# A change to a kernel

A Trainium2 kernel in raw Bass. Each change is traced through the code before it is run; then its result is given, and at the end why.

## The inputs

From the reference program:

~~~python
D_MODEL = 1024
BATCH = 1
SEQ = 512
DEPTH = 2
DEC_BATCH = 8
DEC_SEQ = 4
PAST_LEN = 4096
PAGE_SIZE = 128
N_HEADS = 4
HEAD_K = 128
HEAD_V = 128
MIX_K = N_HEADS * HEAD_K
MIX_V = N_HEADS * HEAD_V
CONV_W = 4
CONV_DIM = 2 * MIX_K + MIX_V
CHUNK = 64
N_BRANCH = 3
D_FF = -(-8 * D_MODEL // (3 * 256)) * 256
ROPE_BASE = 10000.0
EPS = 1e-6
F_TINY = 1e-30
_SPLITS = (('gdn_q', MIX_K), ('gdn_k', MIX_K), ('gdn_v', MIX_V), ('gdn_z', MIX_V),
           ('gdn_a', N_HEADS), ('gdn_b', N_HEADS),
           ('ret_q', MIX_K), ('ret_k', MIX_K), ('ret_v', MIX_V), ('ret_g', MIX_V),
           ('hg_q', MIX_K), ('hg_f', MIX_K), ('hg_i', MIX_V), ('hg_g', MIX_V),
           ('merge', N_BRANCH * D_MODEL))
N_IN = sum(s for _, s in _SPLITS)
kernel_name = 'hybrid_gdn_retnet_hgrn2_gated_merge_step'
_drawn_inputs = setup_inputs
def setup_inputs(seed: int = 0) -> dict:
    key = jax.random.key(seed)
    ks = jax.random.split(key, 32)
    f32 = jnp.float32
    def nrm(k, shape, s):
        return jax.random.normal(k, shape, f32) * s
    return {
        'x_prompt': nrm(ks[0], (BATCH, SEQ, D_MODEL), 1.0),
        'x_sample': nrm(ks[1], (DEC_BATCH, DEC_SEQ, D_MODEL), 1.0),
        'state_gdn': nrm(ks[2], (DEPTH, DEC_BATCH, N_HEADS, HEAD_K, HEAD_V), 0.1),
        'state_gdn_conv': nrm(ks[3], (DEPTH, DEC_BATCH, CONV_W - 1, CONV_DIM), 1.0),
        'state_ret': nrm(ks[4], (DEPTH, DEC_BATCH, N_HEADS, HEAD_K, HEAD_V), 0.1),
        'state_hgrn': nrm(ks[5], (DEPTH, DEC_BATCH, N_HEADS, HEAD_K, HEAD_V), 0.1),
        'c_prompt': nrm(ks[6], (BATCH, D_MODEL), 1.0),
        'c_sample': nrm(ks[7], (DEC_BATCH, D_MODEL), 1.0),
        'w_in': nrm(ks[8], (DEPTH, D_MODEL, N_IN), D_MODEL ** -0.5),
        'conv_w': nrm(ks[9], (DEPTH, CONV_W, CONV_DIM), CONV_W ** -0.5),
        'gdn_a_log': jnp.log(jax.random.uniform(ks[10], (DEPTH, N_HEADS), f32, 1.0, 16.0)),
        'gdn_dt_bias': nrm(ks[11], (DEPTH, N_HEADS), 0.1),
        'gdn_norm': 1.0 + nrm(ks[12], (DEPTH, HEAD_V), 0.02),
        'hgrn_lb': nrm(ks[13], (DEPTH, MIX_K), 0.5),
        'hgrn_norm': 1.0 + nrm(ks[14], (DEPTH, HEAD_V), 0.02),
        'w_branch': nrm(ks[15], (DEPTH, N_BRANCH, MIX_V, D_MODEL), MIX_V ** -0.5),
        'w_out': nrm(ks[16], (DEPTH, D_MODEL, D_MODEL), D_MODEL ** -0.5),
        'w_ada': nrm(ks[17], (DEPTH, D_MODEL, 6 * D_MODEL), 0.5 * D_MODEL ** -0.5),
        'b_ada': nrm(ks[18], (DEPTH, 6 * D_MODEL), 0.01),
        'norm_mix': 1.0 + nrm(ks[19], (DEPTH, D_MODEL), 0.02),
        'norm_ffn': 1.0 + nrm(ks[20], (DEPTH, D_MODEL), 0.02),
        'w_gate_up': nrm(ks[21], (DEPTH, D_MODEL, 2 * D_FF), D_MODEL ** -0.5),
        'w_down': nrm(ks[22], (DEPTH, D_FF, D_MODEL), D_FF ** -0.5),
        'final_norm': 1.0 + nrm(ks[23], (D_MODEL,), 0.02),
    }
def setup_inputs(seed=0):
    import zlib
    import numpy as np
    out = dict(_drawn_inputs(seed))
    spreads = {}
    factors = {'gdn_dt_bias': 4.085,
     'gdn_norm': 30.067,
     'hgrn_norm': 25.355,
     'norm_ffn': 7.09,
     'final_norm': 8.391}
    for name, (base, spread) in spreads.items():
        noise = np.random.default_rng([zlib.crc32(name.encode()), seed]).standard_normal(out[name].shape)
        drawn = base * np.exp(spread * noise) if base else spread * noise
        out[name] = __import__('jax').numpy.asarray(drawn.astype(out[name].dtype))
    for name, factor in factors.items():
        out[name] = (out[name] * factor).astype(out[name].dtype)
    return out
~~~

## The kernel

This version passes the check below. Parts that the changes do not touch are left out, as marked.

~~~python
from contextlib import ExitStack
import numpy as np
import concourse.bass as bass
from concourse import mybir
F32 = mybir.dt.float32
F32R = mybir.dt.float32r
U32 = mybir.dt.uint32
ALU = mybir.AluOpType
ACT = mybir.ActivationFunctionType
P = 128
D = 1024
DEPTH = 2
SEQ = 512
NS, LS = 8, 4
# ... lines 15 to 20 left out
KD = D // P
HALF, PH, SH = 272, 256, 16
T = 2 * HALF
NCH = SEQ // P
SW = NS * LS
LEVELS = 7
S_LEVELS = 2
KF = 11
NCQ = 12
NJ = 1 + NS
BLK = H * P
LEVEL_FILL = (2, 1, 1)
GATE_TURN = 10
P_CONV = 0
P_NMIX = P_CONV + NCQ * CONV_W
P_NFFN = P_NMIX + KD
P_BADA = P_NFFN + KD
P_GNORM = P_BADA + 6 * KD
P_HNORM = P_GNORM + 1
P_ALOG = P_HNORM + 1
# ... lines 41 to 46 left out
C_SIN = C_COS + T
C_DRET = C_SIN + T
C_IRET = C_DRET + H * P
C_DRETS = C_IRET + H * P
C_END = C_DRETS + H * SW
C_ENDS = C_END + H
C_INCL = C_ENDS + H
C_INCLS = C_INCL + P
# ... lines 55 to 61 stand in the diff
def constants():
    f = np.float32
    c = np.zeros((P, C_ALL), f)
    c[:, C_ID:C_ID + P] = np.eye(P)
# ... lines 66 to 87 left out
    reset = np.ones(T)
# ... lines 89 to 92 left out
    c[:, C_INCL:C_INCLS] = s <= t
    c[:SW, C_INCLS:C_SEQ] = ((s <= t) & (s // LS == t // LS))[:SW, :SW]
    c[:, C_SEQ:C_HOT] = s // LS == np.arange(NS)
    for i in range(8):
# ... lines 97 to 102 stand in the diff
    def __init__(self, eng, own):
        self.eng, self.own, self.n = eng, own, {}
    def next(self, sem, n=1):
        self.n[sem] = self.n.get(sem, 0) + n
        self.eng.wait_ge(sem, self.n[sem])
# ... lines 108 to 111 left out
    def link(self, ins):
        self.n[self.own] = self.n.get(self.own, 0) + 1
        ins.then_inc(self.own, 1)
    def settle(self):
        self.eng.wait_ge(self.own, self.n[self.own])
def stream():
    tiles, slabs = [], []
# ... lines 119 to 124 left out
    def block(name, table, first, count):
        for i in range(count):
# ... lines 127 to 155 left out
for at, (name, _, _) in enumerate(TILES):
    BASE.setdefault(name, at)
# ... lines 158 to 165 left out
class Feed:
    def __init__(self, first):
        self.tile, self.step = first, 0
    def take(self, n, limit):
        while n and self.tile < limit:
            at = self.tile, self.step
# ... lines 172 to 175 left out
            yield at
# ... lines 177 to 184 left out
def trunk(nc, consts_in, x_in, c_in, params_in, fnorm_in, lb_in, conv_in, w_first, w_ret, w_hg, w_merge, w_out,
          w_gu, w_dn, w_ada_first, w_ada, s_gdn, s_ret, s_hg, y_out, gdn_p, conv_out, ret_p, hg_p, gdn_s, ret_s, hg_s):
    ctx = ExitStack()
    def sb(name, shape, dt=F32):
        return ctx.enter_context(nc.sbuf_tensor(name, shape, dt))
    sems = {}
    def sig(name):
        if name not in sems:
            sems[name] = ctx.enter_context(nc.semaphore(name))
        return sems[name]
    X = sb("x", [P, KD, T])
    HH = sb("h_hi_lo", [P, 2, KD, T], F32R)
    raw = sb("w_raw", [P, 2, D])
    whl = sb("w_hi_lo", [P, 2, 2, D], F32R)
    C = sb("consts", [P, C_W])
    PR = sb("params", [P, P_W])
# ... lines 201 to 207 stand in the diff
    SCT = sb("gated_sample", [P, SW])
    SCG = sb("scale_gain", [P, KD, NJ])
    SMP = sb("sample_cols", [P, 16, SW])
    RWO = sb("rows", [P, T])
    WORK = sb("work", [P, T])
    with ExitStack() as plain:
        BR = plain.enter_context(nc.sbuf_tensor("tiles", [P, 32 * T], F32))
        R = plain.enter_context(nc.sbuf_tensor("scratch", [P, 16 * T], F32))
    with ExitStack() as split:
        AH = split.enter_context(nc.sbuf_tensor("ffn_hi_lo", [P, 2, KF, T], F32R))
        split.enter_context(nc.sbuf_tensor("between", [P, 18 * T], F32))
        OH = split.enter_context(nc.sbuf_tensor("o_hi_lo", [P, 2, H, T], F32R))
    GP = ctx.enter_context(nc.psum_tensor("gemm_psum", [P, 4, 512], F32))
    B = ctx.enter_context(nc.psum_tensor("mix_psum", [P, 4, 512], F32))
    brt = BR[:, :].rearrange("p (i t) -> p i t", t=T)
    X_flat = X[:, :, :].rearrange("p k t -> p (k t)")
    S8 = X_flat[:, 0:H * NS * P].rearrange("p (h b v) -> p h b v", h=H, b=NS)
    MG = R[:, 0:KD * T].rearrange("p (i t) -> p i t", t=T)
# ... lines 226 to 234 left out
    def cols(c):
        o = c // 2 * HALF + c % 2 * P
        return slice(o, o + P)
    def even(ap, m):
        return ap.rearrange("p i (n u t) -> p i n u t", u=2, t=m)[:, :, :, 0, :]
    def odd(ap, m):
# ... lines 241 to 248 stand in the diff
    onec = MISC[:, 3:4]
    EGE = MISC[:, 16:16 + 2 * H].rearrange("p (c h) -> p c h", c=2)
    def heads(mem, o, w):
        return mem[:, o:o + H * w].rearrange("p (h t) -> p h t", h=H)
    XPW = 3 + SEQ + NS * (3 + LS)
    COW = XPW - 3
    XP = [R[:, i * XPW:(i + 1) * XPW] for i in range(2)]
    CO = [R[:, (2 + i) * XPW:(3 + i) * XPW] for i in range(2)]
    o = 4 * XPW
    sq_l2 = [R[:, o + i * T:o + (i + 1) * T] for i in range(2)]
    A1, A2 = R[0:H, o + 2 * T:o + 3 * T], R[0:H, o + 3 * T:o + 4 * T]
    RESET = R[:, o + 4 * T:o + 5 * T]
    ABROW = R[0:64, o + 5 * T:o + 6 * T]
    o = 7680
    ROW = R[:, o:o + T]
    ROWS = R[:, o + T:o + T + SW]
    o += T + SW
    COL = R[:, o:o + 60].rearrange("p (c j) -> p c j", c=5)
    CE = R[:, o + 60:o + 120].rearrange("p (c j) -> p c j", c=5)
    CONV1 = R[:, o + 120:o + 120 + NCQ * 27].rearrange("p (i j) -> p i j", i=NCQ)
    CONV0 = brt[:, 31, 0:NCQ * NS * 3].rearrange("p (i j) -> p i j", i=NCQ)
    GQ, GK, GV, GZ = 0, 4, 8, 12
    RQ, RK, RV, RG = 16, 20, 24, 28
    KK, HQ, HF, HV, HG = 0, 4, 8, 12, 16
    order = ("bgk", "kend", "v", "sc", "a", "t", "u", "x")
    sets = []
    for p in range(2):
        t = {n: heads(R, p * 3840 + i * BLK, P if n != "x" else 64) for i, n in enumerate(order)}
        t.update(eg=t["u"], dt=t["t"], w=t["a"], uv=t["t"])
# ... lines 278 to 280 left out
    small = {n: heads(R, i * NAR, SW) for i, n in enumerate(names)}
    o = len(names) * NAR
    for i, n in enumerate(("bgk", "kend", "v")):
        small[n] = heads(R, o + i * BLK, P)
    def pair_of(name):
        a = names.index(name) * NAR
        return R[:, a:a + 2 * NAR].rearrange("p (u h t) -> p u h t", u=2, h=H)
    US = small["bgk"][0:SW]
    rsets = [{"kend": heads(BR, 8 * T + p * 2 * BLK, P), "sc": heads(BR, 8 * T + (2 * p + 1) * BLK, P)} for p in range(2)]
    def compact(tile):
        o = tile * T
        return {"sc": heads(BR, o, SW), "kend": heads(BR, o + NAR, P), "v": heads(BR, o + NAR + BLK, P)}
    rsm, hsm = compact(20), compact(24)
    HSC = BR[:, 20 * T:20 * T + NCH * BLK].rearrange("p (c h t) -> p c h t", c=NCH, h=H)
    UM = [[BR[:, (first + 2 * j) * T:(first + 2 * j) * T + NS * P].rearrange("p (b v) -> p b v", b=NS) for j in range(2)]
# ... lines 296 to 299 left out
    sq_m = [brt[:, 20, :], WORK[:, :]]
    RSTD = RWO[:, :]
    YP = [brt[:, 21, :], brt[:, 22, :]]
    TN = brt[:, 23:31, :]
# ... lines 304 to 313 stand in the diff
        name, i = source
        if name in ("first", "ret", "hg", "out"):
            return [({"first": w_first, "ret": w_ret, "hg": w_hg, "out": w_out}[name][l, i], 0)]
        m = int(name[-1])
# ... lines 318 to 332 left out
    free = [sig(f"bank_{i}_free") for i in range(4)]
    own = {e: sig(f"{e}_steps") for e in ("vector", "scalar", "gpsimd", "tensor")}
    def gp(tile, p0=0, p1=P):
        return GP[p0:p1, tile % 2 * 2:tile % 2 * 2 + 2, 0:HALF]
    def bank4(b, w=P, parts=P, inner=P):
        return B[0:parts, b, 0:H * w].rearrange("p (h t) -> p h t", h=H)[:, :, 0:inner]
# ... lines 339 to 343 left out
        return S_LEVELS if c == NCH else LEVELS
    def hg_bank(lv, half):
        return 2 * half + lv % 2
    with nc.Block() as block:
# ... lines 348 to 354 stand in the diff
            for s in ("consts_landed", "x_landed", "fnorm_landed"):
                sp.wait_ge(sig(s), 16)
# ... lines 357 to 369 stand in the diff
            dve.wait_ge(sig("lb_landed"), 16)
            top, tot = MISC[:, 8:8 + H], MISC[:, 12:12 + H]
            k.settle()
# ... lines 373 to 402 left out
    with nc.Fori(0, DEPTH) as l:
        with nc.Block() as block:
            @block.sync
            def _(sp):
                k = Counts(sp, None)
                sp.dma_start(PR[:, :], params_in[l]).then_inc(sig("params_landed"), 16)
                for i in range(4):
                    sp.dma_start(ada_group[i], w_ada_first[l, i]).then_inc(sig(f"ada_group_landed_{i}"), 16)
                sp.dma_start(CONV0[:, :, :], conv_in[l]).then_inc(sig("conv_landed"), 16)
                sp.dma_start(y_out[:, :, :], X[:, :, :]).then_inc(sig("stored_x"), 16)
                feed = Feed(ROWS_END)
                at = [0]
                def load_slabs(upto):
                    while at[0] < min(upto, len(SLABS)):
                        n = at[0]
                        at[0] += 1
                        words = SLABS[n][1] * P
                        if n >= 2:
                            sp.wait_ge(split_done, n - 1)
                        for src, o in load_parts(l, n):
                            sp.dma_start(raw[:, n % 2, o:o + src.shape[-1]], src).then_inc(landed[n % 2], 16)
# ... lines 424 to 428 left out
                def load_states(n):
                    if n == 0:
                        sp.wait_ge(sig("stored_x"), 16)
                        sp.wait_ge(sig("modulation_ready"), 1)
                    else:
                        sp.wait_ge(sig("stored_sample"), 16 * H * n)
                    for h in range(H):
                        sp.dma_start(S8[:, h], (s_gdn, s_ret, s_hg)[n][l, :, h].rearrange("b k v -> k b v")
                                     ).then_inc(sig("states_landed"), 16)
                def store_prompt(n):
                    k.next(sig("prompt_state_done"))
                    sp.dma_start((gdn_p, ret_p, hg_p)[n][l].rearrange("h k v -> k h v"), ST[:, :, :]
                                 ).then_inc(sig("stored_prompt"), 16)
                def store_states(n):
                    for h in range(H):
                        k.next(sig("sample_state_done"))
                        sp.dma_start((gdn_s, ret_s, hg_s)[n][l, :, h].rearrange("b k v -> k b v"), S8[:, h]
                                     ).then_inc(sig("stored_sample"), 16)
                def load_ada(j):
                    s = j % ADA_SLOTS
                    if j >= ADA_SLOTS:
                        sp.wait_ge(sig("ada_used"), j - ADA_SLOTS + 1)
                    sp.dma_start(ada_slot[s], w_ada[l, j]).then_inc(sig(f"ada_landed_{s}"), 16)
                load_slabs(3)
                sp.wait_ge(sig("ada_turned"), 1)
                sp.dma_start(RESET, consts_in[:, C_RESET:C_RESET + T]).then_inc(sig("reset_landed"), 16)
                for j in range(ADA_SLOTS):
                    load_ada(j)
                load_states(0)
                ada = ADA_SLOTS
                for n in range(CONV_END):
                    load_slabs(n + 4)
                    for _ in ADA_STEPS if n else ():
                        if ada < 4 * KD:
                            load_ada(ada)
                            ada += 1
                feed.tile = CONV_END
                fill(KD, Z_END)
                sp.wait_ge(sig("conv_saved"), 1)
                sp.dma_start(conv_out[l], CONV1[:, :, :]).then_inc(sig("stored_conv"), 16)
# ... lines 469 to 481 left out
                sp.wait_ge(sig("stored_sample"), 16 * H * 3)
                sp.dma_start(X[:, :, :], y_out[:, :, :]).then_inc(sig("x_back"), 16)
                drain(len(TILES))
                sp.wait_ge(sig("stored_conv"), 16)
                sp.wait_ge(sig("stored_prompt"), 16 * 3)
# ... lines 487 to 498 left out
            def _(pe):
                k = Counts(pe, own["tensor"])
                pe.nop().then_inc(sig("square_slot_free"), 2)
                def acquire(b):
                    k.next(free[b])
                def k_tile(tile, step, fresh=None):
# ... lines 505 to 514 left out
                    for p, (a, b) in enumerate(((0, 0), (0, 1), (1, 0))):
                        for h in range(2):
                            mm = pe.matmul(GP[:, 2 * (tile % 2) + h, 0:HALF], whl[:, n % 2, a, j * P:(j + 1) * P],
                                           rhs[:, b, step, h * HALF:(h + 1) * HALF],
                                           start=step == 0 and p == 0, stop=last and p == 2)
                    if j == kt - 1:
                        mm.then_inc(slab_done, 1)
# ... lines 522 to 525 left out
                def drain(limit, fresh=None, count=0):
# ... lines 527 to 531 left out
                def per_head(bank, product, done=None):
                    acquire(bank)
                    for h in range(H):
                        mm = product(h)
                    mm.then_inc(done or full[bank], 1)
# ... lines 537 to 542 left out
                def square_sum(i, count, lhs, rows, sq):
# ... lines 544 to 547 left out
                    for h in range(2):
                        mm = pe.matmul(B[0:rows, h, 0:HALF], lhs, sq[i % 2][:, h * HALF:(h + 1) * HALF],
                                       start=i == 0, stop=i == count - 1)
                    mm.then_inc(sig("square_slot_free"), 1)
# ... lines 552 to 557 left out
                def out_and_state(b0, qg, sc, kend, val):
                    acquire(b0)
                    for h in range(H):
                        pe.matmul(hcol(b0, P, h), ST[:, h, :], qg[h], start=True, stop=False)
                        mm = pe.matmul(hcol(b0, P, h), val[h], sc[:, h, :], start=False, stop=True)
                    mm.then_inc(full[b0], 1)
                    per_head(b0 + 1, lambda h: pe.matmul(hcol(b0 + 1, P, h), kend[h], val[h], start=True, stop=True))
                def sample_outputs(n):
# ... lines 566 to 568 left out
                    if n == 0:
                        both = B[:, 1, 0:2 * H * SW].rearrange("p (u h t) -> p u h t", u=2, h=H)
                        wq = pair_of("w")
                        def u_and_q(h):
                            pe.matmul(both[:, :, h, :], val[:, h, :], pair_of("u")[0:SW, :, h, :], start=True,
                                      stop=False, skip_group_check=True)
                            for b in range(NS):
                                at = slice(b * LS, (b + 1) * LS)
                                mm = pe.matmul(both[:, :, h, at], S8[:, h, b, :], wq[:, :, h, at],
                                               start=False, stop=b == NS - 1, skip_group_check=True)
                            return mm
# ... lines 580 to 582 left out
                        per_head(1, lambda h: pe.transpose(B[0:SW, 1, h * P:(h + 1) * P], t["ut"][:, h, :], ident))
                        fill(2, RG_END)
                        k.peek(free[1])
# ... lines 586 to 588 left out
                    def with_state(h):
                        pe.matmul(hcol(2, SW, h), val[:, h, :], t["sc"][0:SW, h, :], start=True, stop=False,
                                  skip_group_check=True)
                        for b in range(NS):
                            at = slice(b * LS, (b + 1) * LS)
                            mm = pe.matmul(hcol(2, SW, h)[:, at], S8[:, h, b, :], SMP[:, h, at], start=False,
                                           stop=b == NS - 1, skip_group_check=True)
                        return mm
                    per_head(2, with_state)
                def sample_states(n, h, limit):
                    ke = (small, rsm, hsm)[n]["kend"]
                    k.next(sig("masked_values"))
                    for half in range(2):
                        acquire(2 + half)
                        pe.matmul(B[:, 2 + half, :], ke[0:SW, h, :], UM[n][h % 2][0:SW, 4 * half:4 * half + 4, :],
                                  start=True, stop=True).then_inc(full[2 + half], 1)
                        fill(1, limit)
                def out_norm(n, limit):
                    if n == 1:
                        k.next(sig("outputs_ready"))
                        for i in range(H):
                            for h in range(2):
                                b = 2 * (i % 2) + h
                                acquire(b)
                                pe.matmul(B[:, b, 0:HALF], ones, brt[:, RQ + i, h * HALF:(h + 1) * HALF],
# ... lines 614 to 619 left out
                        sample_states(n, h, limit)
                    k.next(sig("rows_ready"))
                    for i in range(H):
                        spread(i, i)
# ... lines 624 to 642 stand in the diff
                    j = ada[0]
# ... lines 644 to 668 stand in the diff
                k.next(sig("rows_ready"))
                for at, i in enumerate((4, 5, 6, 7, 0, 1, 2, 3)):
                    spread(i, at)
                    fill(1, Z_END)
# ... lines 673 to 676 left out
                def gdn_gates(c):
                    w, t, b0 = gdn_parts(c)
                    rows = ROWS if c == NCH else ROW[:, cols(c)]
                    for bank, p0, m in ((b0, 0, P), (b0 + 1, 32, w)):
                        per_head(bank, lambda h: pe.matmul(hcol(bank, w, h, m), sel[p0:p0 + H, h, 0:m],
                                                           rows[p0:p0 + H, :], start=True, stop=True))
                def gdn_products(c, against):
                    w, t, b0 = gdn_parts(c)
                    kk, r = tiles_of(c, GK, 4), tiles_of(c, *against)
                    per_head(b0, lambda h: pe.matmul(hcol(b0, w, h, w), kk[h], r[h], start=True, stop=True))
                def gdn_level(chunks, lv, limit):
                    m = 1 << lv
                    parts = [(c,) + gdn_parts(c) for c in chunks]
                    def columns(bank, w, h):
                        return B[0:w, bank, h * w // 2:(h + 1) * w // 2].rearrange("p (n t) -> p n t", t=m)
                    for c, w, t, b0 in parts:
                        if lv == 0:
                            k.next(sig(f"decayed_keys_{c % 2}"))
                        else:
                            k.peek(free[b0 + 1])
                        per_head(b0, lambda h: pe.matmul(
                            columns(b0, w, h), t["a"][0:w, h, :],
                            even((ident[0:w, 0:w].unsqueeze(1) if lv == 0 else t["t"][0:w, h:h + 1, :]), m)[:, 0],
                            start=True, stop=True))
                    fill(LEVEL_FILL[0], limit)
                    if lv:
                        for c, w, t, b0 in parts:
                            k.peek(free[b0])
# ... lines 705 to 708 left out
                    for c, w, t, b0 in parts:
                        if lv:
                            k.peek(free[b0 + 1])
                        per_head(b0, lambda h: pe.transpose(hcol(b0, w, h, w), t["t"][0:w, h, :], ident[0:w, 0:w]))
                    fill(LEVEL_FILL[2], limit)
                def gdn_finish(c, limit):
# ... lines 715 to 725 left out
                    for h in range(H):
                        pe.matmul(hcol(b0 + 1, P, h), t["u"][:, h, :], t["v"][:, h, :], start=True, stop=False)
                        mm = pe.matmul(hcol(b0 + 1, P, h), t["w"][:, h, :], ST[:, h, :], start=False, stop=True)
                    mm.then_inc(full[b0 + 1], 1)
# ... lines 730 to 773 left out
                def ret_scores(c):
                    w, t, b0 = ret_parts(c)
                    kk, q = tiles_of(c, RK, 4), tiles_of(c, RQ, 0)
# ... lines 777 to 804 left out
                def hg_level(lv, half):
                    m = 1 << lv
                    k.next(sig(f"hg_factors_{half}"))
                    bank = hg_bank(lv, half)
                    acquire(bank)
                    for j in range(2):
                        at = cols(2 * half + j)
                        for h in range(H):
                            o = (j * H + h) * 64
                            mm = pe.matmul(B[:, bank, o:o + 64].rearrange("p (n t) -> p n t", t=m), brt[:, KK + h, at],
                                           odd(brt[:, HQ + h:HQ + h + 1, at], m)[:, 0], start=True, stop=True)
                    mm.then_inc(full[bank], 1)
# ... lines 817 to 873 left out
                drain(BASE["silu0"], sig("h_ready"), KD)
# ... lines 875 to 877 left out
                for h in range(2):
                    mm = pe.matmul(B[:, h, 0:HALF], ones, sq_m[0][:, h * HALF:(h + 1) * HALF], start=True, stop=True)
                mm.then_inc(sig("x_sums"), 1)
                drain(BASE["down0"], sig("h_ready"), KD)
# ... lines 882 to 885 left out
            def _(dve):
                k = Counts(dve, own["vector"])
                def release(*banks):
                    k.settle()
                    for b in banks:
                        dve.nop().then_inc(free[b], 1)
                def say(name):
                    k.settle()
                    dve.nop().then_inc(sig(name), 1)
# ... lines 895 to 907 left out
                def modulate(shift, scale, gain):
# ... lines 909 to 930 left out
                    for i in range(KD):
                        k.settle()
                        if i + 1 < KD:
                            if i:
                                dve.wait_ge(sig("h_ready"), h_base[0] + i)
                            whole(i + 1)
                        k.next(sig("h_hi"))
                        dve.tensor_tensor(prompt(HH[:, 1, i, :]), prompt(YP[i % 2]), prompt(HH[:, 0, i, :]).bitcast(F32),
                                          ALU.subtract).then_inc(sig("h_ready"), 1)
                    h_base[0] += KD
                h_base = [0]
                def add_gated(tile, gate, squares=False):
# ... lines 943 to 954 left out
                    dve.nop().then_inc(buf_free[tile % 2], 1)
# ... lines 956 to 970 left out
                def forget(tile):
                    i = TILES[tile][1]
                    wait_evacuated(tile)
                    f, kk = brt[:, HF + i, :], brt[:, KK + i, :]
# ... lines 975 to 979 left out
                def branch(tile, n):
# ... lines 981 to 988 left out
                    dve.nop().then_inc(buf_free[tile % 2], 1)
# ... lines 990 to 1007 left out
                for b in range(4):
                    dve.nop().then_inc(free[b], 1)
                dve.nop().then_inc(sig("rope_slot_free"), 2)
                dve.nop().then_inc(sig("merge_slot_free"), 2)
# ... lines 1012 to 1126 left out
                def update_state(decay, c, bank):
# ... lines 1128 to 1132 left out
                    dve.nop().then_inc(sig("prompt_state_done" if c == NCH - 1 else "state_ready"), 1)
# ... lines 1134 to 1150 left out
                def sample_states(n, h, limit):
                    if h == 0:
                        k.next(sig("states_landed"), 16 * H)
                    for half, bank in enumerate((2, 3)):
                        k.next(full[bank])
                        if n == 1:
                            at = S8[:, h, 4 * half:4 * half + 4, :].rearrange("p b v -> p (b v)")
# ... lines 1158 to 1168 left out
                def out_norm(n, limit):
# ... lines 1170 to 1192 left out
                    for i in range(H):
# ... lines 1194 to 1197 left out
                        dve.nop().then_inc(sig("o_value"), 1)
# ... lines 1199 to 1252 left out
                def gdn_columns(c, lv):
# ... lines 1254 to 1259 left out
                    if lv:
                        ins.then_inc(free[b0], 1)
                    else:
# ... lines 1263 to 1265 left out
                        dve.tensor_tensor(te, te, x.unsqueeze(3), ALU.add).then_inc(free[b0], 1)
                    k.skip(full[b0])
                def gdn_add(c, lv):
# ... lines 1269 to 1272 left out
                    dve.tensor_tensor(te, te, B[0:w, b0 + 1, 0:H * hw].rearrange("p (h n t) -> p h n t", h=H, t=m),
                                      ALU.add).then_inc(free[b0 + 1], 1)
# ... lines 1275 to 1337 left out
                def ret_scores(c):
                    w, t, b0 = ret_parts(c)
                    q = SMP[:, 0:H, :] if c == NCH else brt[:, RQ:RQ + H, cols(c)]
                    at = C_DRETS if c == NCH else C_DRET
# ... lines 1342 to 1382 left out
                def place_level(sc, bank, w, n, lv):
# ... lines 1384 to 1386 left out
                    dve.copy_predicated(odd(sc, m), bc(keep.unsqueeze(1), data.shape), data).then_inc(free[bank], 1)
                def hg():
                    q, kk, ff = (brt[:, i:i + H, :] for i in (HQ, KK, HF))
# ... lines 1390 to 1396 left out
                    for half in range(2):
                        for c in (2 * half, 2 * half + 1):
                            k.next(full[c])
                            dve.tensor_tensor(HSC[:, c], bank4(c), bc(ident.unsqueeze(1), [P, H, P]), ALU.mult
                                              ).then_inc(free[c], 1)
# ... lines 1402 to 1405 left out
                    for lv in range(LEVELS):
                        for half in range(2):
                            bank = hg_bank(lv, half)
# ... lines 1409 to 1415 left out
                    dve.tensor_tensor(hsm["sc"][0:SW], bank4(0, SW, SW, SW), bc(ident[0:SW, 0:SW].unsqueeze(1), [SW, H, SW]),
                                      ALU.mult).then_inc(free[0], 1)
# ... lines 1418 to 1442 left out
                def low_merged(i):
                    k.next(sig("m_hi"))
                    dve.tensor_tensor(HH[:, 1, i, :], MG[:, i, :], HH[:, 0, i, :].bitcast(F32), ALU.subtract
                                      ).then_inc(sig("h_ready"), 1)
# ... lines 1447 to 1461 left out
                dve.nop().then_inc(sig("ffn_slot_free"), 1)
                for f in range(2):
                    if f:
                        dve.wait_ge(slab_done, last_slab(BASE["silu1"] - 1) + 1)
                    for i in range(KF):
# ... lines 1467 to 1471 left out
                        dve.nop().then_inc(buf_free[tile % 2], 1)
                        dve.nop().then_inc(sig("ffn_slot_free"), 1)
# ... lines 1474 to 1480 left out
            def _(act):
                k = Counts(act, own["scalar"])
                def f(out, in_, func, **kw):
                    return act.activation(out, in_, func, **kw)
# ... lines 1485 to 1501 left out
                def evacuate(tile):
                    name, i, _ = TILES[tile]
                    if name == "rope":
# ... lines 1505 to 1507 left out
                        f(halves(tmp[0:64, :]), gp(tile, 64, P), ACT.Copy)
                        f(halves(tmp[64:P, :]), gp(tile, 0, 64), ACT.Copy).then_inc(sig("swapped"), 1)
                    elif name == "ret_v":
                        take(tile, brt[:, RV + i, :], ACT.Copy)
                    elif name == "gdn_z":
                        take(tile, brt[:, GZ + i, :], ACT.Silu)
                    elif name == "ret_g":
                        take(tile, brt[:, RG + i, :], ACT.Silu)
# ... lines 1516 to 1524 left out
                    elif name == "hg_v":
                        take(tile, brt[:, HV + i, :], ACT.Copy)
                    elif name == "hg_q":
                        take(tile, brt[:, HQ + i, :], ACT.Copy)
# ... lines 1529 to 1543 left out
                act.wait_ge(sig("params_landed"), 16)
                f(neg_a, PR[0:H, P_ALOG:P_ALOG + 1], ACT.Exp).then_inc(sig("a_exp"), 1)
                for i in range(KD):
                    square(X[:, i, :], sq_m[i % 2])
# ... lines 1548 to 1554 stand in the diff
                    i, xp = n - 1, XP[n % 2]
                    xs = xp[:, 3 + SEQ:].rearrange("p (b t) -> p b t", b=NS)
                    if n > 2:
                        act.wait_ge(sig("conv_done"), n - 2)
                    wait_tile(n)
                    f(halves(xp[:, 3:3 + SEQ]), gp(n)[:, :, 0:PH], ACT.Copy)
                    f(xs[:, :, 3:].rearrange("p (a b) t -> p a b t", a=2), by_seq(gp(n)[:, :, PH:HALF]), ACT.Copy
                      ).then_inc(buf_free[n % 2], 1)
                    f(xs[:, :, 0:3], CONV0[:, i, :].rearrange("p (b t) -> p b t", b=NS), ACT.Copy
# ... lines 1564 to 1566 left out
                    f(c1[:, 0:3], xp[:, SEQ:SEQ + 3], ACT.Copy)
                    ins = f(c1[:, 3:].rearrange("p (b t) -> p b t", b=NS), xs[:, :, 4:7], ACT.Copy)
# ... lines 1569 to 1573 left out
                def conv_output(n):
# ... lines 1575 to 1577 left out
                    f(prompt(tile), halves(co[:, 0:SEQ]), ACT.Silu)
                    for a in range(2):
                        ins = f(sample(tile)[:, a].rearrange("p (b t) -> p b t", t=LS), conv_samples(co, a), ACT.Silu)
                    ins.then_inc(sig("conv_slot_free"), 1)
# ... lines 1582 to 1590 stand in the diff
                        k.next(sig("gate_args"))
                        k.link(f(A2, A2, ACT.Exp))
                        k.settle()
                        f(A2, A2, ACT.Ln, bias=onec[0:H, :])
# ... lines 1595 to 1616 left out
                def gdn_level(chunks, lv, limit):
# ... lines 1618 to 1624 left out
                    for c in chunks:
                        w, t, b0 = gdn_parts(c)
                        filled(b0)
                        f(t["u"][0:w], bank4(b0, w, w, w), ACT.Copy).then_inc(free[b0], 1)
                    fill(LEVEL_FILL[2], limit)
                def masked_values(n, h):
# ... lines 1631 to 1633 left out
                    for b in range(NS):
                        ins = f(UM[n][h % 2][0:SW, b, :], val[:, h, :], ACT.Copy, scale=C[0:SW, C_SEQ + b:C_SEQ + b + 1])
                    ins.then_inc(sig("masked_values"), 1)
                def sample_outputs(n, limit):
                    if n == 0:
# ... lines 1639 to 1641 left out
                        act.nop().then_inc(free[1], 1)
                        act.nop().then_inc(sig("ut_copied"), 1)
# ... lines 1644 to 1647 left out
                def gdn_finish(c, limit):
                    w, t, b0 = gdn_parts(c)
                    filled(b0)
                    f(t["w"], bank4(b0, w, P, w), ACT.Copy, scale=-1.0).then_inc(free[b0], 1)
# ... lines 1652 to 1656 left out
                    f(t["uv"], bank4(b0 + 1), ACT.Copy).then_inc(free[b0 + 1], 1)
# ... lines 1658 to 1660 left out
                def outputs(c, bank, first):
                    filled(bank)
                    f(brt[:, first:first + H, cols(c)], bank4(bank), ACT.Copy).then_inc(free[bank], 1)
# ... lines 1664 to 1697 left out
                def out_norm(n, limit):
# ... lines 1699 to 1712 left out
                    for i in range(H):
                        k.next(sig("o_value"))
                        f(OH[:, 0, i, :], brt[:, (GZ, RG, HG)[n] + i, :], ACT.Copy).then_inc(sig("o_hi"), 1)
# ... lines 1716 to 1721 left out
                def ret():
                    fill(2, M0_END)
                    def turn(c):
# ... lines 1725 to 1728 left out
                        f(v, bank4(b0 + 1, P, w), ACT.Copy).then_inc(free[b0 + 1], 1)
# ... lines 1730 to 1747 left out
                def hg():
# ... lines 1749 to 1752 left out
                    for c in range(NCH):
                        k.next(sig("values_turned"))
                        f(brt[:, HV:HV + H, cols(c)], bank4(c), ACT.Copy).then_inc(free[c], 1)
# ... lines 1756 to 1760 left out
                    for c in range(NCH):
                        k.next(sig("keys_turned"))
                        f(brt[:, KK:KK + H, cols(c)], bank4(c), ACT.Copy).then_inc(free[c], 1)
# ... lines 1764 to 1766 left out
                    f(hsm["v"][0:SW], bank4(1, P, SW), ACT.Copy).then_inc(free[1], 1)
                    for c in range(NCH):
# ... lines 1769 to 1772 left out
                        elif c == 2:
                            k.next(sig("keys_turned"))
                            f(hsm["kend"][0:SW], bank4(1, P, SW), ACT.Copy).then_inc(free[1], 1)
# ... lines 1776 to 1787 left out
                for i in range(KD):
                    k.next(sig("merged"))
                    f(HH[:, 0, i, :], MG[:, i, :], ACT.Copy).then_inc(sig("m_hi"), 1)
                k.next(sig("x_sums"))
                f(halves(RSTD), B[:, 0:2, 0:HALF], ACT.Sqrt, scale=1.0 / D, bias=epsc).then_inc(sig("root_ready"), 1)
# ... lines 1793 to 1798 left out
    with nc.Block() as block:
# ... lines 1800 to 1809 left out
        def _(pe):
            for i in range(KD):
                pe.wait_ge(sig("square_ready"), i + 1)
                for h in range(2):
                    mm = pe.matmul(B[:, h, 0:HALF], ones, sq_m[i % 2][:, h * HALF:(h + 1) * HALF],
                                   start=i == 0, stop=i == KD - 1)
                mm.then_inc(sig("square_slot_free"), 1)
# ... lines 1817 to 1826 left out
        def _(sp):
            for i in range(KD):
                sp.wait_ge(sig("y_ready"), i + 1)
                sp.dma_start(y_out[:, i, :], X[:, i, :]).then_inc(sig("stored_y"), 16)
            sp.wait_ge(sig("stored_y"), 16 * KD)
# ... lines 1832 to 1906 left out
~~~

## The check

Each version is built for the chip and then run in the instruction-level simulator with its race detector on. The run must end, and the outputs must be finite and agree with the reference within bounds. A version can fail by a data race, a semaphore race, a deadlock, NaN or inf, wrong values, a read of memory that it has not written, or a refusal by the build. The simulator fills memory that was never written with NaN and refuses most reads of bytes that still belong to an earlier tile.

## Change 1, to the kernel above

~~~diff
--- before.py
+++ after.py
@@ -55,7 +55,8 @@
 C_SEQ = C_INCLS + SW
 C_HOT = C_SEQ + NS
 C_SEL = C_HOT + 64
-C_ONE = C_SEL + 8 * P
+C_JOIN = C_SEL + 8 * P
+C_ONE = C_JOIN + 16
 C_W = C_ONE + P
 C_RESET = C_W
 C_ALL = C_RESET + T
@@ -97,6 +98,8 @@
         c[:, C_HOT + 8 * i + i] = 1
         c[i, C_SEL + i * P:C_SEL + (i + 1) * P] = 1
         c[32 + i, C_SEL + i * P:C_SEL + (i + 1) * P] = 1
+    for j in range(NJ):
+        c[j::32, C_JOIN + j] = 1
     c[:, C_ONE:C_W] = 1
     return c
 class Counts:
@@ -201,7 +204,7 @@
     MOD = sb("mod", [P, 6 * KD, NJ])
     LB = sb("lb", [P, DEPTH, H])
     LBC = sb("lb_layer", [P, 2, H])
-    CS = sb("silu_c", [P, KD, NJ])
+    CS = sb("silu_c", [P, KD, 32])
     ST = sb("state", [P, H, P])
     FN = sb("final_norm", [P, KD])
     MISC = sb("misc", [P, 64])
@@ -241,8 +244,9 @@
         return ap.rearrange("p i (n u t) -> p i n u t", u=2, t=m)[:, :, :, 1, :]
     ident = C[:, C_ID:C_ID + P]
     hot = C[:, C_HOT:C_SEL].rearrange("p (i j) -> p i j", i=8)
-    sel = C[:, C_SEL:C_ONE].rearrange("p (i j) -> p i j", i=8)
+    sel = C[:, C_SEL:C_JOIN].rearrange("p (i j) -> p i j", i=8)
     ones = C[:, C_ONE:C_W]
+    join = C[:, C_JOIN:C_JOIN + NJ]
     keys_by_query = C[:, C_UP:C_COS].bitcast(U32).rearrange("p (l t) -> p l t", l=LEVELS)
     neg_a = MISC[0:H, 1:2]
     epsc = MISC[:, 2:3]
@@ -304,10 +308,13 @@
     YS = WORK[:, 0:KD * SW].rearrange("p (a i t) -> p a i t", a=2, i=KD)
     ADG = 4
     ada_group = [BR[:, 0:ADG * D], BR[:, ADG * D:2 * ADG * D], R[:, 0:ADG * D], R[:, ADG * D:2 * ADG * D]]
-    ADR = BR[0:NJ, 16 * T:16 * T + 2 * D]
-    ADA_SLOTS = 4
+    ADR = BR[:, 16 * T:16 * T + 2 * D]
+    ADA_SLOTS = 8
     ada_slot = [BR[:, 12 * T + i * D:12 * T + (i + 1) * D] for i in range(ADA_SLOTS)]
-    ADA_STEPS = (1, 4, 6)
+    ada_part = [R[:, 6624 + i * 512:7136 + i * 512] for i in range(2)]
+    ADA_STEPS = (3, 5, 6)
+    ADA_LOT = len(ADA_STEPS)
+    ADA_LOTS = -(-4 * KD // ADA_LOT)
     PAIRS = ((0, 1), (2, 3))
     def load_parts(l, n):
         source, kt = SLABS[n]
@@ -348,7 +355,7 @@
         @block.sync
         def _(sp):
             sp.dma_start(LB[:, :, :], lb_in[:, :, :]).then_inc(sig("lb_landed"), 16)
-            sp.dma_start(CS[:, :, :], c_in[:, :, :]).then_inc(sig("c_landed"), 16)
+            sp.dma_start(SCG[:, :, :], c_in[:, :, :]).then_inc(sig("c_landed"), 16)
             sp.dma_start(FN[:, :], fnorm_in[:, :]).then_inc(sig("fnorm_landed"), 16)
             sp.dma_start(C[:, :], consts_in[:, 0:C_W]).then_inc(sig("consts_landed"), 16)
             sp.dma_start(X[:, :, :], x_in[:, :, :]).then_inc(sig("x_landed"), 16)
@@ -357,13 +364,14 @@
         @block.scalar
         def _(act):
             act.wait_ge(sig("c_landed"), 16)
-            act.activation(CS[:, :, :], CS[:, :, :], ACT.Silu)
+            act.activation(CS[:, :, 0:NJ], SCG[:, :, :], ACT.Silu)
             act.wait_ge(sig("lb_shifted"), 1)
             act.activation(LB[:, :, :], LB[:, :, :], ACT.Exp).then_inc(sig("lb_exp"), 1)
         @block.vector
         def _(dve):
             k = Counts(dve, own["vector"])
             k.link(dve.memset(MISC[:, :], 0.0))
+            k.link(dve.memset(CS[:, :, NJ:], 0.0))
             k.settle()
             k.link(dve.memset(epsc, EPS))
             k.link(dve.memset(onec, 1.0))
@@ -624,19 +632,24 @@
                         fill(2, limit)
                     for h in range(2, H):
                         sample_states(n, h, limit)
+                def conditioned(bank, at, w):
+                    for kk in range(KD):
+                        p0 = 32 * (kk % 4)
+                        mm = pe.matmul(B[p0:p0 + 32, bank, at], CS[:, kk, :], w[:, kk, :], start=kk < 4, stop=kk >= 4,
+                                       skip_group_check=True)
+                    return mm
                 for i in range(KD):
                     square_sum(i, KD, ones, P, sq_m)
                 for i in range(2 * KD // ADG):
                     acquire(2 + i % 2)
                     pe.wait_ge(sig(f"ada_group_landed_{i}"), 16)
                     w = ada_group[i].rearrange("p (k m) -> p k m", k=KD)
-                    for kk in range(KD):
-                        mm = pe.matmul(B[0:NJ, 2 + i % 2, :], CS[:, kk, :], w[:, kk, :], start=kk == 0, stop=kk == KD - 1)
+                    mm = conditioned(2 + i % 2, slice(0, 4 * P), w)
                     mm.then_inc(sig("ada_group_used"), 1)
                 acquire(2)
                 k.peek(free[3])
                 for i in range(2 * KD):
-                    mm = pe.transpose(B[:, 2, i * NJ:(i + 1) * NJ], ADR[:, i * P:(i + 1) * P], ident[0:NJ, 0:NJ])
+                    mm = pe.matmul(B[:, 2, i * NJ:(i + 1) * NJ], ADR[:, i * P:(i + 1) * P], join, start=True, stop=True)
                 mm.then_inc(sig("ada_turned"), 1)
                 ada = [0]
                 def ada_tile():
@@ -644,25 +657,36 @@
                     if j == 4 * KD:
                         return
                     ada[0] += 1
-                    if j == 0:
-                        acquire(2)
+                    if j % ADA_LOT == 0:
+                        acquire(3)
                     pe.wait_ge(sig(f"ada_landed_{j % ADA_SLOTS}"), 16 * (j // ADA_SLOTS + 1))
                     w = ada_slot[j % ADA_SLOTS].rearrange("p (k m) -> p k m", k=KD)
-                    for kk in range(KD):
-                        mm = pe.matmul(B[:, 2, j * NJ:(j + 1) * NJ], w[:, kk, :], CS[:, kk, :], start=kk == 0, stop=kk == KD - 1)
+                    p0 = j % ADA_LOT * P
+                    mm = conditioned(3, slice(p0, p0 + P), w)
                     mm.then_inc(sig("ada_used"), 1)
+                def ada_join(g):
+                    k.next(sig("ada_lot_copied"))
+                    if g == 0:
+                        acquire(2)
+                    for j in range(g * ADA_LOT, min((g + 1) * ADA_LOT, 4 * KD)):
+                        o = j % ADA_LOT * P
+                        mm = pe.matmul(B[:, 2, j * NJ:(j + 1) * NJ], ada_part[g % 2][:, o:o + P], join, start=True, stop=True)
+                    mm.then_inc(sig("ada_lot_joined"), 1)
                 for n in range(CONV_END):
                     for tile, step in feed.take(KD, CONV_END):
                         k_tile(tile, step, sig("h_ready") if n == 0 else None)
                         if n and step in ADA_STEPS:
                             ada_tile()
+                    if 2 <= n <= ADA_LOTS:
+                        ada_join(n - 2)
                     if 4 <= n < 4 + 2 * H:
                         square_sum(n - 4, 2 * H, hot[:, n - 4, :], 8, sq_l2)
                     if n == GATE_TURN:
                         k.next(sig("gate_rows_ready"))
                         per_head(3, lambda c: pe.transpose(B[:, 3, c * P:(c + 1) * P], ROW[:, cols(c)], ident))
                 fill(2, Z_END)
-                pe.wait_ge(sig("ada_used"), 4 * KD)
+                ada_join(ADA_LOTS - 1)
+                pe.wait_ge(sig("ada_lot_joined"), ADA_LOTS)
                 pe.nop().then_inc(full[2], 1)
                 acquire(3)
                 pe.transpose(B[0:SW, 3, 0:P], ROWS, ident).then_inc(full[3], 1)
@@ -1548,7 +1572,7 @@
                 root(P, 1.0 / D)
                 for i in range(2 * KD // ADG):
                     k.next(sig("ada_group_used"))
-                    f(ADR[:, i * 4 * P:(i + 1) * 4 * P], B[0:NJ, 2 + i % 2, :], ACT.Copy).then_inc(free[2 + i % 2], 1)
+                    f(ADR[:, i * 4 * P:(i + 1) * 4 * P], B[:, 2 + i % 2, :], ACT.Copy).then_inc(free[2 + i % 2], 1)
                 high_parts(0)
                 act.wait_ge(sig("conv_landed"), 16)
                 def conv_input(n):
@@ -1582,9 +1606,21 @@
                     if i < 2 * H:
                         act.wait_ge(sig("conv_slot_free"), n)
                         square(tile, sq_l2[i % 2])
+                def ada_copy(g):
+                    count = min(ADA_LOT, 4 * KD - g * ADA_LOT)
+                    act.wait_ge(sig("ada_used"), g * ADA_LOT + count)
+                    if g >= 2:
+                        act.wait_ge(sig("ada_lot_joined"), g - 1)
+                    k.link(f(ada_part[g % 2][:, 0:count * P], B[:, 3, 0:count * P], ACT.Copy))
+                    k.settle()
+                    act.nop().then_inc(free[3], 1)
+                    act.nop().then_inc(sig("ada_lot_copied"), 1)
+                ada_copy(0)
                 conv_input(1)
                 for n in range(1, NCQ + 1):
                     if n < NCQ:
+                        if n < ADA_LOTS:
+                            ada_copy(n)
                         conv_input(n + 1)
                     conv_output(n)
                     if n == 5:
~~~

### Trace

**Step 1. Hunks in order.**
- Constants: `C_JOIN` (16 columns) goes between `C_SEL` and `C_ONE`, with `c[j::32, C_JOIN + j] = 1`.
- `CS` grows from [P, 8, 9] to [P, 8, 32].
- `sel` ends at `C_JOIN`; `join` is the new [128, 9] view.
- `ADR` now spans all partitions. `ADA_SLOTS` goes 4 to 8, all in `BR`. `ada_part` is two 512-float areas of `R`. `ADA_STEPS` has three steps, `ADA_LOT` = 3, `ADA_LOTS` = 11.
- First block: `c_in` lands in `SCG`, Silu writes `CS[:, :, 0:NJ]`, and VectorE clears the rest.
- PE: `conditioned` writes four partition quadrants of bank 2 or 3. The transposes of `ADR` become matmuls against `join`. `ada_tile` writes bank 3, and `ada_join` writes bank 2.
- ScalarE: `ADR` copy on 128 partitions. New `ada_copy` releases `free[3]` and raises `ada_lot_copied`.

**Step 2. Constants and CS.** Column j of `join` holds ones at rows j, j+32, j+64, j+96, for j = 0..8. The 16 columns hold these nine, and C grows by 64 bytes per partition. `CS` grows by 8·23·4 = 736 bytes, a small growth. Columns 9..31 are written by `dve.memset(CS[:, :, NJ:], 0.0)`, linked and followed by `k.settle()`. Columns 0..8 are written from `SCG` after `c_landed`. PE reads them in a later block. Every byte has a writer.

**Step 3. conditioned.** For kk = 0..3, p0 = 0, 32, 64, 96 with start true; for kk = 4..7 the same four quadrants accumulate. Could one start erase another's partial sum? The Trainium skill's PSUM page gives the clear as bank × written quadrant; each output is exactly 32 partitions, so the four groups are separate. In bank 3 the next tile of the lot starts at column 128 or 256. Its start clears only bits, not the finished columns' data. Output starts at 0/32/64/96 are legal column tiles. The widest output is 512 fp32, one bank.

**Step 4. join arithmetic.** `out[m, j] = sum_p ADR[p, m] * join[p, j]` adds the four quadrant partials for condition j. Rows 9..31 of each quadrant are zero because of the padded stationary columns, so all 128 rows are finite. The result layout [128, 9] per tile matches the removed form. All K rows are written by `f(ADR[...], B[:, 2 + i % 2, :])` on 128 partitions.

**Step 5. Lots and counts.** Trip n = 1 runs tiles j = 0, 1, 2: `acquire(3)` at j = 0. ScalarE `ada_copy(0)` waits `ada_used` ≥ 3, copies, settles and releases bank 3. Trip n = 2 runs j = 3..5, then `ada_join(0)`. Middle trip n = 6: j = 15..17, lot 5, then join 4. Trip n = 11: j = 30, 31, lot 10, count 2, then join 9; join 10 comes after the loop. `ada_copy` is called for 0 and for n = 1..10, eleven in all. Join outputs end at column 32·9 = 288. Does ScalarE block PE? `ada_copy(n)` needs lot n, done in PE tile n+1; that tile's accumulator needs only tile n−1 evacuated, which already happened. No cycle is visible there.

**Step 6. Bank 3 at the gate turn.** At n = 10, lot 9 (j = 27..29) is issued first, then `per_head(3, ...)` acquires after `ada_copy(9)` releases. Lot 10 at n = 11 waits for the gate turn's consumer, whose lines are omitted. The printed counts balance.

**Step 7. ada_part.** The areas are R floats 6624..7136 and 7136..7648. `ABROW` ends at 4·571 + 6·544 = 5548, and `ROW` starts at 7680, so the conv scratch does not touch them. `ada_group[3]` (4096..8192) was fully read before `ada_turned`. Reuse for g ≥ 2 waits `ada_lot_joined` ≥ g−1. Whether the second gdn set (R 3840..7680) is written before join 10 is in lines left out; it is not used for the verdict.

**Step 8. The eight slots.** Slot i is BR floats 6528 + 1024i up to 7552 + 1024i:
- slot 3: 9600..10624
- slot 4: 10624..11648
- slot 5: 11648..12672
- slot 6: 12672..13696
- slot 7: 13696..14720

The end is inside 32·544 = 17408. Who else owns 10624..14720? `sq_m[0]` is tile 20: 10880..11424. `YP` is tiles 21 and 22: 11424..11968 and 11968..12512. `TN` is tiles 23..30: 12512..16864. With four slots the last float was 10624, below tile 20. The new slots 4 to 7 lie on all three.

**Step 9. Are those accesses ordered?** The sync queue runs `sp.wait_ge(sig("ada_turned"), 1)`, the RESET load, then `for j in range(ADA_SLOTS): load_ada(j)`. Inside `load_ada`, the only wait is under `if j >= ADA_SLOTS`, so j = 4..7 go out at once. The wait for `modulation_ready` is in `load_states(0)`, issued later. `ada_turned` orders the last reads of `ADR` and the groups, and it comes after PE's square sums over `sq_m`, so tile 20 is safe at that point.

The modulation is different. It needs the shift and scale columns that PE puts in bank 2 with the matmul that raises `ada_turned`, so VectorE's modulation follows that same event. Its printed loop calls `whole(i + 1)` and then reads `YP[i % 2]` in `dve.tensor_tensor(prompt(HH[:, 1, i, :]), prompt(YP[i % 2]), ...)`. For i = 0 this reads 11424..11968, where slot 4 writes 11424..11648 and slot 5 writes from 11648. For i = 1 it reads 11968..12512, inside slot 5. Both sides start from `ada_turned`, and no printed semaphore joins them: `h_hi` comes from ScalarE and `ada_landed_*` is awaited by PE only.

**Step 10. The other direction.** PE first reads slots 4 and 5 at j = 4, 5 in trip n = 2, after `ada_landed`. VectorE's later writes of `YP` could also overwrite freshly landed weights, spoiling values as well. The unordered pair exists whichever side wins.

**Step 11. Weighing.** The quadrant accumulation, the join and the lot handshake hold by the printed lines. The enlarged slot ring overlaps `YP` (and `TN`) while the mix modulation uses them, with no ordering. A race detector should meet this in layer 0, before any output comparison. The forecast is a data race between the loads of slots 4 and 5 and VectorE's accesses of `YP`. Wrong values would be the consequence behind it.

Verdict before the run: it fails with a data race (chance of passing: 5 in 100).

### Result

The version failed with a data race.

~~~text
RaceCondition: Single-core race (core 0)
WRITE(tiles) without proper synchronization with prior op WRITE(tiles) which is DVE instruction #44, but this WRITE is only synchronized with DVE instructions through #14. The current op is SDMA packets on HWDGE queue of SP (qSPDynamicHW) engines 0,1,2,3,4,5,6,7,8,9,10,11,12,13,14,15 (#20 on engine 0).
Prior Instruction I-12618 : DVE TensorScalarPtr wait:S[h_ready]>=3 out=[dt.float32@tiles_set+11424:[[17408, 128], [272, 2], [1, 256]]] in=[dt.float32@tiles_set+14688:[[17408, 128], [272, 2], [1, 256]], dt.float32@scale_gain_set+36:[[72, 128], [1, 1]], dt.float32@mod_set+36:[[432, 128], [1, 1]]] op0=AluOpType.mult reverse0=False op1=AluOpType.add reverse1=False apply_transpose=False is_tensor_scalar_addr=False is_scalar_tensor_tensor=False is_tensor_tensor_scan=False negate_second_output=False  update:S[vector_steps]++1
Current Instruction I-239 :  SP DMACopy out=[dt.float32@tiles_set+10624:[[17408, 128], [1, 1024]], R64[SP_bcreg0_lo:SP_bcreg0_hi]] in=[dt.float32@in_w_ada_set:R[SP_tmp_237][[1024, 128], [1, 1024]], R64[SP_bcreg0_lo:SP_bcreg0_hi]] queue=qSPDynamicHW mode=Copy oob_is_err=True cce_op=AluOpType.bypass single_packet=False ant_dge_precooked=True  update:S[ada_landed_4]+=16
~~~

## Trying a fix

Step 9 found it: the message's `ada_landed_4` load at 10624 covers `YP[0]` at 11424, written by the VectorE instruction that waits `h_ready` >= 3 and reads `TN` at 14688. Slots 4 to 7 need a wait for the whole modulation, `h_ready` at `KD`, before their first loads.

~~~diff
--- before.py
+++ after.py
@@ -462,4 +462,6 @@
                 sp.dma_start(RESET, consts_in[:, C_RESET:C_RESET + T]).then_inc(sig("reset_landed"), 16)
                 for j in range(ADA_SLOTS):
+                    if j == 4:
+                        sp.wait_ge(sig("h_ready"), KD)
                     load_ada(j)
                 load_states(0)
~~~

The eighth `h_ready` increment follows the last read of `YP`, and the settled `whole` calls before it cover VectorE's reads of `TN`. The sync queue has already issued three slabs and RESET, so the modulation should not wait for it and no cycle appears. Slots 0 to 3 end at 10624, below tile 20. The remaining risk is a fault this race hid: `ada_part` against left-out scratch uses, or another left-out user of tiles 20 to 27. A pass is likelier than not. Chance of passing: 77 in 100.

The patched version deadlocked.

~~~text
DeadlockException: Deadlock detected!
simulate(): machine quiescent with 5 timeline(s) still parked — deadlock:
  Core 0: PE waits for ACT, ACT waits for PE.
  The program has branches, so an instruction said to be still to come may never run.
  Core 0: PE is stuck at I-3505 (EventSemaphore, just before kernel.py:640): bank_3_free (Sem114) is 13 and must be >= 14. ACT I-14642 (Activation, kernel.py:1510) adds 1 on each pass of its loop, and ACT is stuck in that loop at I-14859; 73 more instructions would add to it.
  Core 0: ACT is stuck at I-14859 (EventSemaphore, just before kernel.py:1510): ada_used (Sem146) is 30 and must be >= 32. PE I-2667 (Matmult, kernel.py:640) adds 1 on each pass of its loop, and PE is stuck in that loop at I-3505; 31 more instructions would add to it.
[cut]
~~~

### A second try, on top of the first

The first fault is gone: the run passes the slot loads, and another fault that the race hid now shows in a message that is cut. `bank_3_free` at 13 is one initial release, two group copies and lots 0 to 9. PE has taken two groups, ten lots and the gate turn at n = 10, so `acquire(3)` for lot 10 needs 14. That is the gate turn's release, likely behind ScalarE's `ada_copy(10)`, in a left-out line. That copy waits `ada_used` 32 and sees 30. `ADA_STEPS = (3, 5, 6)` set it off: eleven lots of three reach past `GATE_TURN`. A repair must finish bank 3's lots before the turn. Four steps give eight lots, trips 1 to 8, without moving a turn whose consumer is left out.

~~~diff
--- before.py
+++ after.py
@@ -313,5 +313,5 @@
     ada_slot = [BR[:, 12 * T + i * D:12 * T + (i + 1) * D] for i in range(ADA_SLOTS)]
     ada_part = [R[:, 6624 + i * 512:7136 + i * 512] for i in range(2)]
-    ADA_STEPS = (3, 5, 6)
+    ADA_STEPS = (1, 3, 5, 6)
     ADA_LOT = len(ADA_STEPS)
     ADA_LOTS = -(-4 * KD // ADA_LOT)
~~~

Four tiles fill 512 columns, exactly one bank and one `ada_part` area. Lot 7 ends in trip 8 and `ada_copy(7)` frees bank 3 before trip 10, so the gate turn finds the bank as it did in the passing kernel. The sync queue at trip n waits for `ada_used` up to 4n, which PE reaches in that trip. `ada_join` runs for 0 to 6 in the loop, then 7. Left-out scratch over `ada_part`, or numeric bounds, remain the risk. Chance of passing: 80 in 100.

The patched version passed the check.

The passing run confirms both cures together; neither was run alone with the other absent except the first wait, and the patched version was not run on a chip. The wait on `h_ready` orders the pair, but standing before `load_states(0)` it also holds the state loads, whose own waits are for `stored_x` and `modulation_ready`. Whether that delays them depends on where `modulation_ready` is raised, in a left-out line. The wait and the loads of slots 4 to 7 could stand together after that call. Eight lots take bank 3 before the gate turn. The second try said that a repair must finish bank 3's lots before the turn, which is too strict: the bank's release placed ahead of `ada_copy(10)` on ScalarE would also break the cycle. The deadlock message has PE waiting for ACT, but the line that releases the bank after the gate turn is left out, so its place behind `ada_copy(10)` is inferred.

## Why change 1 failed

The rule comes from the code and the first message: a DMA that the sync queue issues into bytes that a compute engine used earlier in the same block needs a wait that covers the last of those accesses. Before the change the ring of four slots ended below tile 20, so `ada_turned` was enough, and `load_ada` adds a wait only from `if j >= ADA_SLOTS` on.

The second fault has its own rule. An acquire of a bank needs the release of the bank's previous turn, and that release must not stand behind a wait for the work that the acquire begins. Before the change the modulation tiles used bank 2 alone, taken once at j = 0, so the gate turn met no lot in bank 3. With three tiles a lot, lot 10 came after the gate turn, while ScalarE's copy of that lot stood before `conv_input(11)`. With four tiles a lot, every lot is over by trip 8.

A chip would be exposed to the race too. The overlap is physical, and the Trainium skill's overview says engines meet only through semaphores. Weights or modulated values could be spoiled (not run).

The trace in hindsight. Steps 8 and 9 decided the first failure: the slot ranges laid over `YP`, then the sync queue's waits. The recomputed figures agree. Slots 5 to 7 over `YP[1]` and `TN` are the same fault, not named by the message, and the patched version's wait covers them as well.

Step 6 stood at the second fault. It noted that lot 10 waits for the gate turn's consumer, and it stopped at counts that balance. Counts alone do not show the order of the release against `ada_copy(10)`, and the second run deadlocked there. Step 5 looked for a cycle in the lot handshake without the gate turn in it: lot 10 also needs bank 3 back from that turn, so its words that no cycle is visible there came from leaving out this wait. Step 11's statement that the lot handshake holds by the printed lines was therefore false for lot 10.

Step 7 left open when the second gdn set is first written. The passing run met no fault in those areas, now with lots of 512 columns that fill each `ada_part` area. The patched version has no lot after the gate turn, so it does not show which left-out line frees bank 3.

To carry over. When a ring of DMA slots carved from a shared scratch buffer is lengthened, compute each new slot's range against every other view of that buffer. Then check that the wait before its first load, which the ring's own reuse wait skips, covers the last earlier access through those views, and that any later write through them waits for the slot's last use. When a bank gains a second user, check beyond the counts that each release comes ahead of any wait for the next user's work.
